# A change to a kernel

A Trainium2 kernel in Tile. Each change is traced through the code before it is run; then its result is given, and at the end why.

## The inputs

From the reference program:

~~~python
D_MODEL = 1024
BATCH = 1
SEQ = 256
DEPTH = 1
PLE_DIM = 256
D_POOL = 512
POOL_WINDOWS = (2, 4, 8, 16)
N_POOL_GROUPS = len(POOL_WINDOWS)
POOL_GROUP = D_POOL // N_POOL_GROUPS
D_ATTN = D_MODEL - D_POOL
N_HEADS = 8
HEAD_DIM = D_ATTN // N_HEADS
MOBA_BLOCK = 256
MOBA_TOPK = 3
Q_CHUNK = 32
NUM_BUCKETS = 32
MAX_DISTANCE = 128
D_FF = 2816
CONV_WIDTH = 3
EPS = 1e-6
D_IN = D_POOL + 3 * D_ATTN
DEPTH_2 = 2
N_MEM = 256
N_MIXERS = 3
HEAD_DIM_2 = 64
MIX_HEADS = 12
MIX_WIDTH = MIX_HEADS * HEAD_DIM_2
XA_HEADS = 4
XA_WIDTH = XA_HEADS * HEAD_DIM_2
OUT_IN = MIX_WIDTH + XA_WIDTH
ROPE_THETA = 500000.0
ROT_DIM = HEAD_DIM_2 // 4
LN_EPS = 1e-5
RMS_EPS = 1e-6
DEEPNORM_ALPHA = (2.0 * DEPTH_2) ** 0.25
DEEPNORM_BETA = (8.0 * DEPTH_2) ** -0.25
NSA_KV_HEADS = 4
NSA_GROUP = MIX_HEADS // NSA_KV_HEADS
NSA_KV_WIDTH = NSA_KV_HEADS * HEAD_DIM_2
CMP_LEN = 32
CMP_STRIDE = 16
CMP_HIDDEN = 128
SEL_BLOCK = 64
SEL_TOPK = 16
WINDOW = 512
NSA_QBLOCK = 32
MLA_Q_RANK = 256
def setup_inputs(seed=0):
    out = dict(first_inputs(seed))
    for name, value in second_inputs(seed + 1).items():
        if name != "x":
            out[name + "_2"] = value
    return out
def setup_inputs(seed=0):
    import zlib
    import numpy as np
    out = dict(_drawn_inputs(seed))
    spreads = {}
    factors = {'conv_b': 3.584,
     'nsa_cmp_pe_2': 6.227,
     'mla_q_norm_2': 8.0,
     'mla_kv_norm_2': 8.0,
     'moe_b_grp_2': 6.314,
     'moe_b_exp_2': 8.0}
    for name, (base, spread) in spreads.items():
        noise = np.random.default_rng([zlib.crc32(name.encode()), seed]).standard_normal(out[name].shape)
        drawn = base * np.exp(spread * noise) if base else spread * noise
        out[name] = __import__('jax').numpy.asarray(drawn.astype(out[name].dtype))
    for name, factor in factors.items():
        out[name] = (out[name] * factor).astype(out[name].dtype)
    return out
~~~

## The kernel

This version passes the check below. Parts that the changes do not touch are left out, as marked.

~~~python
import bisect
import math
from contextlib import ExitStack, contextmanager
import numpy as np
import concourse.bass as bass
import concourse.tile as tile
from concourse import mybir
from concourse.bass import ds
F32 = mybir.dt.float32
F32R = mybir.dt.float32r
BF = mybir.dt.bfloat16
I32 = mybir.dt.int32
# ... lines 13 to 15 left out
S = 256
D = 1024
# ... lines 18 to 20 left out
def _columns(parts):
    at, c = {}, 0
    for name, a in parts:
        at[name] = (c, c + a.shape[1])
        c += a.shape[1]
    return at, np.ascontiguousarray(np.concatenate([a for _, a in parts], 1).astype(np.float32))
# ... lines 27 to 31 left out
def _constants():
    p = np.arange(128)
    causal = np.where(p[None, :] <= p[:, None], 0.0, NEG)
    before = (p[:, None] < p[None, :]).astype(np.float32)
# ... lines 36 to 42 left out
    fn = (np.float32(500000.0) ** (-np.arange(0, 16, 2, dtype=np.float32) / np.float32(16))).astype(np.float32)
    fm = (np.float32(10000.0) ** (-np.arange(0, 32, 2, dtype=np.float32) / np.float32(32))).astype(np.float32)
    for m in range(128):
        j = m % 64
        if j < 16:
            inv_n[m], sgn_n[m], rot_n[m] = fn[j % 8], (-1.0 if j < 8 else 1.0), 1.0
# ... lines 49 to 64 left out
    at, blob = _columns([
# ... lines 66 to 72 left out
    return at, blob, buckets
# ... lines 74 to 76 left out
def _layout(i):
# ... lines 78 to 80 left out
    for l in range(2):
        rb[:20, l] = np.concatenate([f("moe_b_grp_2")[l], f("moe_b_exp_2")[l]])
        w = np.concatenate([f("moe_w_grp_2")[l], f("moe_w_exp_2")[l]], 1)
        rw.append(w.reshape(8, 128, 20).transpose(1, 0, 2).reshape(128, 160))
    pe = f("nsa_cmp_pe_2")[0].reshape(2, 16, 128).transpose(2, 0, 1).reshape(128, 32)
    at, vecs = _columns([
# ... lines 87 to 91 left out
    a = {
        "cblob": CBLOB, "buckets": BUCKETS, "vecs": vecs,
        "x": f("x")[0], "xT": f("x")[0].T, "pT": f("p")[0, 0].T, "memT": f("mem_2")[0].T,
        "positions": f("positions_2").astype(np.int32), "rel_bias": f("rel_bias"),
        "rbrow": rb[:20].T, "rows": np.concatenate([f("g_mix_post"), f("g_ffn_post"), f("ln_g_2").reshape(4, D), f("ln_b_2").reshape(4, D)], 0),
        "w_in": f("w_in")[0], "w_pool": f("w_pool")[0], "w_out": f("w_out")[0], "w_up": f("w_up")[0],
        "w_down": f("w_down")[0], "w_ple": f("w_ple")[0], "w_ple_gate": f("w_ple_gate")[0],
        "nsa_w_in": f("nsa_w_in_2")[0], "cmp_w1": f("nsa_cmp_w1_2")[0], "mla_w_in": f("mla_w_in_2")[0],
        "mla_w_uq": f("mla_w_uq_2")[0], "mla_w_ukv": f("mla_w_ukv_2")[0], "mem_w_kv": f("mem_w_kv_2"),
        "w_out2": f("w_out_2"), "moe_w_gate": f("moe_w_gate_2"), "moe_w_up": f("moe_w_up_2"),
        "moe_w_down": f("moe_w_down_2"),
    }
    return {k: np.ascontiguousarray(v) for k, v in a.items()}, at
class Tile:
    def __init__(self, kind, size, room, dt=F32):
        self.kind, self.size, self.room, self.dt, self.log = kind, size, room, dt, []
# ... lines 108 to 117 stand in the diff
    def __getattr__(self, op):
        return lambda *a, **k: self.plan.record([(self, op, a, k)])
class Plan:
    HOP = 0.2
    SAME = {"DVE": 0.13, "ACT": 0.15, "POOL": 0.06, "PE": 0.0, "SP": 0.0}
# ... lines 123 to 128 stand in the diff
    UNIT = 256
# ... lines 130 to 136 stand in the diff
        self.tensor, self.vector = Engine(self, "PE", nc.tensor), Engine(self, "DVE", nc.vector)
# ... lines 138 to 153 stand in the diff
        self.placed.append(Tile(kind, size, room, dt))
        dims, step = [[size, 128]], size
# ... lines 156 to 170 stand in the diff
                self.spans[key] = self.tc.nc.alloc_sbuf_tensor_at(
                    f"span{len(self.spans)}", [128, t.room * self.UNIT], F32, offset=self.arena_at + t.base * 4)
            whole = self.spans[key]
        n = whole.shape[1]
# ... lines 175 to 181 stand in the diff
        if t is None:
            return None, 0
        if t.size == 0:
            return t, 1
        key = (t.size, offset, tuple(tuple(x) for x in ap.ap))
        if key not in self.cells:
            p0, np_ = offset // t.size, ap.ap[0][1]
            off = np.array([offset % t.size])
            for s, n in ap.ap[1:]:
                off = (off[:, None] + s * np.arange(n if s else 1)[None, :]).ravel()
            row = 0
            for c in np.unique(off * 64 // t.size):
                row |= 1 << int(c)
            bits = 0
            for b in range(p0 // 32, (p0 + np_ - 1) // 32 + 1):
                bits |= row << (64 * b)
# ... lines 198 to 200 left out
    def cost(eng, op, a, k):
        n = a[0].free_size()
        psum = any(isinstance(x, bass.AP) and x.space == bass.MemoryType.PSUM for x in a)
        if op.startswith("dma"):
            return 1.0 if eng == "POOL" else 0.06
        if eng == "PE":
            moving = a[2] if op == "matmul" else a[1]
            passes = 2 if op == "transpose" else 4 if moving.dtype == F32 else 1
            half = a[0].shape[0] <= 64 and n > 128
# ... lines 210 to 212 left out
        held = sum(isinstance(x, bass.AP) and x.free_size() == 1 for x in (a[2:4] if op == "tensor_scalar" else a[2:3]))
        if eng == "ACT":
            held = sum(isinstance(k.get(x), bass.AP) for x in ("scale", "bias"))
            return (0.052 if psum else 0.094) + 0.00083 * n + 0.093 * held + (0.34 if "accum_out" in k else 0.0)
        if eng == "POOL":
            return {"memset": 0.04 + 0.00104 * n, "tensor_copy": 0.12 + 0.0034 * n,
                    "tensor_scalar": 0.33 + 0.00083 * n if held else 0.15 + 0.0034 * n}.get(op, 0.15 + 0.0021 * n)
        fast = op in ("tensor_copy", "tensor_scalar") and not psum
        return 0.069 + (0.061 * held if op in ("tensor_scalar", "scalar_tensor_tensor") else 0.0) + (0.00052 if fast else 0.00104) * n
    def record(self, alts, reads=None, writes=None, name="ALL", cost=2.0, fn=None):
        if fn is None:
            _, op, a, k = alts[0]
            writes = [a[0]] + ([k["accum_out"]] if "accum_out" in k else [])
            reads = [x for x in list(a[1:]) + [v for n, v in k.items() if n != "accum_out"] if isinstance(x, bass.AP)]
        g = self.joint
        if g is None or not g:
            o = Op(len(self.ops), len(self.ops))
            self.ops.append(o)
            if g is not None:
                g.append(o)
            if fn is not None:
                o.alts = [(name, cost, [fn])]
# ... lines 235 to 241 stand in the diff
            o = g[0]
            (e, n, a, k), = alts
            en, c, calls = o.alts[0]
            assert e.name == en
            calls.append((e.real, n, a, k))
            o.alts[0] = (en, c + self.cost(e.name, n, a, k), calls)
        for aps, wr in ((reads, False), (writes, True)):
            for ap in aps:
                t, bits = self.area(ap)
                if t is None:
                    continue
                keep = []
                for p, w, b in t.log:
                    if b & bits and (w or wr) and p is not o:
                        o.deps.add(p)
                    if not (wr and b & ~bits == 0 and p is not o):
                        keep.append((p, w, b))
                if not any(p is o and w == wr and bits & ~b == 0 for p, w, b in keep):
                    keep.append((o, wr, bits))
                t.log = keep
                if t not in o.tiles:
                    o.tiles.append(t)
        return o
    @contextmanager
    def group(self):
        self.joint = []
        yield
        self.joint = None
    @contextmanager
    def filler(self, later=10 ** 6):
        self.later = later
        yield
        self.later = 0
    def either(self, *alts):
        return self.record(list(alts))
    def order(self):
# ... lines 278 to 284 stand in the diff
        version = dict.fromkeys(total, 0)
        kinds = {}
        for o in reversed(ops):
            for d in o.deps:
                d.rank = min(d.rank, o.rank)
        for o in ops:
            o.left = len(o.deps)
            for d in o.deps:
                d.succ.append(o)
            for t in o.tiles:
                if t.first is None:
# ... lines 296 to 302 stand in the diff
        for p, u in use.items():
            assert u.max() <= total[p], (p, int(u.max()), int(u.argmax()))
        engines = ["PE", "DVE", "ACT", "POOL", "SP", "ALL"]
        free = {e: 0.0 for e in engines}
        cand = {e: [] for e in engines}
        front, wire, out, now = 0, 0.0, [], 0.0
        ranks = sorted((o.rank, o.pos) for o in ops)
        lead = 0
        def offer(o):
            for e, _, _ in o.alts:
                bisect.insort(cand[e], (o.rank, o.pos, o))
        for o in ops:
            if o.left == 0:
                offer(o)
        def place(p, r, taken_p, at):
            if p != "arena":
                ok = np.flatnonzero(~taken_p)
                if not len(ok):
                    return None
                i = ok[np.argmin(when[p][ok])]
                return when[p][i], int(i)
            m = len(taken_p) // r
            busy = taken_p[:m * r].reshape(m, r).any(1)
            late = when[p][:m * r].reshape(m, r).max(1)
            ok = np.flatnonzero(~busy)
            if not len(ok):
                return None
            late = np.maximum(late[ok], at)
            keys = [-ok if r < 8 else ok]
            for size in (8, 4, 2):
                if size > r:
                    q = -(-len(taken_p) // size)
                    part = np.append(taken_p, np.ones(q * size - len(taken_p), bool)).reshape(q, size).any(1)
                    keys.append(~part[ok * r // size])
            i = np.lexsort(keys + [late])[0]
            return late[i], int(ok[i]) * r
        def room(o, at):
            new = [t for t in o.tiles if t.kind and not t.live]
            if not new:
                return 0.0, []
            far = o.rank > ranks[lead][0] + self.CLOSE and o.pos > front + self.HEAD
            key = (far, front) + tuple(version[space(t)] for t in new)
            if o.bad == key:
                return None
            need = {}
            for t in new:
                need[space(t)] = need.get(space(t), 0) + t.room
            for t in new:
                p = space(t)
                if t.first > front and (use[p][front:t.first] > total[p] - need[p] - self.MARGIN.get(p, 0)).any():
                    o.bad = key
                    return None
                if far and t.kind in self.FAR:
                    if t.kind in ("ps", "tiny"):
                        full = (~taken[p]).sum() - need[p] < self.FAR[t.kind]
                    else:
                        full = kinds.get(t.kind, 0) >= self.FAR[t.kind]
                    if full:
                        o.bad = key
                        return None
            spots, time = [], 0.0
            marks = {p: taken[p].copy() if len(new) > 1 or far else taken[p] for p in need}
            for t in new:
                p = space(t)
                s = place(p, t.room, marks[p], at)
                if s is None:
                    o.bad = key
# ... lines 370 to 373 left out
                spots.append((t, s[1]))
            if far and "arena" in need:
                left = ~marks["arena"]
                if left.sum() < o.spare or left[:len(left) // 8 * 8].reshape(-1, 8).all(1).sum() < 2:
                    o.bad = key
                    return None
            return time, spots
        def near(o, e):
            return max([t + self.HOP for b in o.tiles if b.kind == "ps" for x, t in b.ends.items() if x != e], default=0.0)
        ticks = {}
        def stream(s, c):
            while c > 1e-9:
                i = int(s / self.TICK + 1e-9)
                rate = 1.0 if ticks.get(i - 1, 0.0) >= 0.375 * self.TICK else 0.5
                use = min((i + 1) * self.TICK - s, c / rate)
                ticks[i] = ticks.get(i, 0.0) + use * rate
                s, c = s + use, c - use * rate
            return s
        while len(out) < n:
            best = None
            for e in engines:
                picks, low = [], None
                f = max(free.values()) if e == "ALL" else free[e]
                for _, _, o in cand[e][:self.LOOK]:
                    s = max(f, o.ready)
                    if best is not None and s >= best[0] or low is not None and s > low + self.NEAR:
                        continue
                    r = room(o, s)
                    if r is None:
                        continue
                    s = max(s, r[0], near(o, e))
                    if o.bytes:
                        s = max(s, wire - self.QUEUE)
                    picks.append((s, o.rank, o, r[1]))
                    if low is None or s < low:
                        low = s
                    if s <= f:
                        break
                if not picks:
                    continue
                s, _, o, spots = min((q for q in picks if q[0] <= low + self.NEAR), key=lambda q: q[1])
                if best is None or s < best[0]:
                    best = (s, e, o, spots)
            if best is None:
                print("STUCK front", front, "lead", ranks[lead], "t", max(free.values()), {p: (~v).sum() for p, v in taken.items()}, kinds)
                for e in engines:
                    for _, _, q in cand[e][:6]: print(" ", e, q.rank, q.pos, q.alts[0][2][0][1:2] if not callable(q.alts[0][2][0]) else "fn", q.bad, [(t.kind, t.live, t.room, t.first, t.last) for t in q.tiles if t.kind], [int(use[space(t)][front:t.first].max()) for t in q.tiles if t.kind and not t.live and t.first > front])
# ... lines 421 to 426 stand in the diff
                    free[x] = end
            else:
                free[e] = end
            if o.bytes:
                wire = max(wire, end + 1.3) + o.bytes * 2.778e-6
                end = wire + 0.9
            o.done, o.end = True, end
            for a in o.alts:
                cand[a[0]].remove((o.rank, o.pos, o))
            for t, i in spots:
                p = space(t)
                t.live, t.base = True, i * {"arena": self.UNIT, "tiny": 16, "ps": 0}[p]
                t.at = i
                taken[p][i:i + t.room] = True
                kinds[t.kind] = kinds.get(t.kind, 0) + 1
# ... lines 442 to 444 left out
            for t in o.tiles:
                t.left -= 1
                t.end = max(t.end, end)
                t.ends[e] = end
                if t.left == 0 and t.kind:
                    p = space(t)
                    taken[p][t.at:t.at + t.room] = False
                    when[p][t.at:t.at + t.room] = t.end + self.HOP
                    kinds[t.kind] -= 1
                    use[p][front:t.last + 1] -= t.room
                    version[p] += 1
            while front < n and ops[front].done:
                front += 1
            while lead < n - 1 and ops[ranks[lead][1]].done:
                lead += 1
            for q in o.succ:
                q.left -= 1
                lag = self.SAME.get(e, self.HOP) if all(a[0] == e for a in q.alts) and not o.bytes else self.HOP
                q.ready = max(q.ready, end + lag)
                if q.left == 0:
                    offer(q)
            out.append((s, e, c, o, calls))
        self.out = out
        return out
    def emit(self):
        real = self.real
        for _, _, _, _, calls in self.order():
            for call in calls:
                if callable(call):
                    call()
                else:
                    eng, op, a, k = call
                    getattr(eng, op)(*[real(x) for x in a], **{n: real(x) for n, x in k.items()})
ARENA = 190
TINY = 64
class K:
    def __init__(self, es, tc, A, vat, dbg):
# ... lines 482 to 491 stand in the diff
        return self.nc.tile(shape, dt, "mid")
    def sml(self, shape=(S,), dt=F32):
        return self.nc.tile(list(shape), dt, "sml")
# ... lines 495 to 501 stand in the diff
        return self.nc.stay(self.dram.tile(shape, F32, name=name), 0)
    def hilo(self):
        return self.big([8, S], F32R), self.big([8, S], F32R)
    def load(self, src, shape):
        t = self.big(shape)
        self.nc.sync.dma_start(t, src)
        return t
    def chunk(self, w, r0, nr, c0, ncol):
        return self.load(w[r0:r0 + nr, c0:c0 + ncol].rearrange("(k p) f -> p k f", p=128), [nr // 128, ncol])
    def c(self, name):
        a, b = CAT[name]
        return self.cst[:, a:b]
    def v(self, name, i=None, n=1):
        a, b = self.vat[name]
        return self.vecs[:, a:b] if i is None else self.vecs[:, a + i:a + i + n]
# ... lines 517 to 519 left out
    def row_bcast(self, row):
        t = self.nc.tile([D], F32, "row")
        r = self.A["rows"][row:row + 1, :]
        self.nc.sync.dma_start(t, bass.AP(tensor=r.tensor, offset=r.offset, ap=[[0, 128], [1, D]]))
# ... lines 524 to 547 left out
    def split(self, src, shape):
        t = self.nc.tile([2] + shape, F32R, "fill" if self.nc.later >= 10 ** 6 else "ws")
# ... lines 550 to 556 left out
    def rsqrt(self, v):
        nc = self.nc
        i, t, a = self.tiny(1, I32), self.tiny(), self.tiny()
# ... lines 560 to 562 left out
        for _ in range(3):
            r = self.tiny()
# ... lines 565 to 568 left out
    def rms_r(self, s0, s1, r2=None):
        nc = self.nc
        m = self.tiny()
        if s1 is not None:
            nc.vector.tensor_add(m, s0, s1)
            s0 = m
        if r2 is not None:
# ... lines 576 to 579 left out
        if r2 is not None:
            q = self.tiny()
# ... lines 582 to 599 left out
    def feat_tile(self, w, h, evac):
        p = self.ps()[:, :S]
        for kk in range(2):
            wv = self.split(w[:, 4 * kk:4 * kk + 4], [4] + list(w.shape[2:]))
# ... lines 604 to 608 left out
    def tok256(self, w, c0, h, evac):
        wc = self.chunk(w, 0, D, c0, 256)
        ps = [self.ps()[:, :256] for _ in range(2)]
# ... lines 612 to 626 left out
    def tok512(self, w, c0, h, ks=range(8), late=False):
        Y = [self.ps(), self.ps()]
        wait = []
        for n, k in enumerate(ks):
# ... lines 631 to 634 left out
            if late and n >= 4:
                wait.append((k, wv))
# ... lines 637 to 642 left out
    def trans(self, x, t, n, h, gain=None):
# ... lines 644 to 651 left out
        if gain is None:
# ... lines 653 to 658 left out
    def attend(self, score, spans, scale, coef=None, bias=None):
# ... lines 660 to 663 left out
        for qt in range(2):
            nk, Pq = spans[qt], P[qt]
            nm, sm = self.tiny(2), self.tiny(2)
            sv = score(qt)
            if bias is not None:
# ... lines 669 to 678 left out
            if coef is not None:
# ... lines 680 to 695 left out
    def pv_causal(self, o, vs, pt, start=True, stop=True):
        mm = self.nc.tensor.matmul
        for s in range(2):
            mm(o[64 * s:64 * s + 64, :S], vs[s][:, 0], pt[s][:, 0:2], start=start, stop=False)
        for s in range(2):
            mm(o[64 * s:64 * s + 64, 128:S], vs[s][:, 1], pt[s][:, 2], start=False, stop=stop)
    def halves(self, s):
        return slice(64 * s, 64 * s + 64)
    def setup(self):
        nc, A = self.nc, self.A
        n = A["vecs"].shape[1]
        self.vecs = self.stay([128, n], "vecs")
        nc.sync.dma_start(self.vecs[:, :16], A["vecs"][:, :16])
        self.cst = self.stay([128, CBLOB.shape[1]], "cst")
        self.ident = self.c("ident")
        self.ones = self.stay([128, 128], "ones")
# ... lines 712 to 717 stand in the diff
        nc.sync.dma_start(self.vecs[:, 16:], A["vecs"][:, 16:])
        r = A["rbrow"]
        nc.sync.dma_start(self.rb, bass.AP(tensor=r.tensor, offset=r.offset, ap=[[0, 128], [20, 2], [1, 20]]))
        nc.gpsimd.memset(self.ones, 1.0)
        for t, s in ((self.identb, self.ident), (self.causalb, self.c("causal")), (self.befb, self.c("before")), (self.onesb, self.ones)):
            nc.vector.tensor_copy(t, s)
    def routers(self):
        nc = self.nc
        rw = self.v("rw").rearrange("p (l k n) -> p l k n", l=2, k=8)
        for l in range(2):
            p = self.ps()
            with nc.group():
                for k in range(8):
                    nc.tensor.matmul(p[:, :20], self.v("ln_b", 16 * l + k).to_broadcast([128, 128]), rw[:, l, k], start=(k == 0), stop=(k == 7))
            nc.vector.tensor_add(self.rb[:, l], self.rb[:, l], p[:, :20])
            nc.vector.tensor_mul(rw[:, l], rw[:, l], self.v("ln_g", 16 * l, 8).unsqueeze(2).to_broadcast([128, 8, 20]))
    def relative_bias(self):
# ... lines 735 to 747 left out
        nc.sync.dma_start(rev, bass.AP(tensor=scr.tensor, offset=scr.offset, ap=[[1, 128], [384, 8], [1, S]]))
# ... lines 749 to 768 left out
    def pool_mix(self, g, u, mixT):
        nc = self.nc
        w_ = 2 << g
        cur, width = u[:, g], 1
        while width < w_:
# ... lines 774 to 778 left out
        nc.vector.tensor_mul(cur[:, :w_ - 1], cur[:, :w_ - 1], self.cst[:, f:f + w_ - 1])
        pl = self.sml()
        nc.vector.scalar_tensor_tensor(pl, cur, 1.0 / w_, u[:, g], op0=OP.mult, op1=OP.subtract)
# ... lines 782 to 786 left out
    def block1(self):
# ... lines 788 to 790 left out
        xT, w0 = self.big([8, S]), self.big([8, 256])
        xTs = A["xT"].rearrange("(k p) t -> p k t", p=128)
        w0s = W[:, 512:768].rearrange("(k p) f -> p k f", p=128)
        for a in range(0, 8, 2):
            nc.sync.dma_start(xT[:, a:a + 2], xTs[:, a:a + 2])
# ... lines 796 to 799 left out
        for k in range(8):
            g = self.v("g_mix_pre", k)
            self.scaled(h[0][:, k], xT[:, k], g)
            nc.vector.scalar_tensor_tensor(h[1][:, k], xT[:, k], g, h[0][:, k], op0=OP.mult, op1=OP.subtract)
# ... lines 804 to 809 left out
        for t in range(2):
            ss, dump = self.tiny(), self.mid([D])
            nc.scalar.activation(dump, x[:, t], AF.Square, accum_out=ss)
            r_tok.append(self.rms_r(ss, None))
# ... lines 814 to 857 left out
        for t in range(2):
            ss, dump = [self.tiny() for _ in range(4)], self.mid([512])
# ... lines 860 to 871 left out
            r2s.append(r2)
# ... lines 873 to 875 left out
    def mlp(self, x, h, r2s, R2):
# ... lines 877 to 881 left out
        def down(c, a):
            wd = self.chunk(A["w_down"], 256 * c, 256, 0, D)
            last = []
            for j in range(2):
                for n in range(2):
                    wv = self.split(wd[:, j, n * 512:n * 512 + 512], [512])
                    if c == 10:
                        last.append((j, n, wv))
# ... lines 890 to 894 left out
        before = None
        for c in range(11):
            a = self.mid([2, 2, S], F32R)
            ge = []
            def gate(j, p):
# ... lines 900 to 906 left out
                ge.append(cv)
# ... lines 908 to 912 left out
            if before is not None:
# ... lines 914 to 929 left out
        for t in range(2):
            ss, dump = [self.tiny() for _ in range(2)], self.mid([512])
# ... lines 932 to 952 left out
    def rope_tables(self):
# ... lines 954 to 958 left out
        nc.sync.dma_start(pi, bass.AP(tensor=p.tensor, offset=p.offset, ap=[[0, 128], [1, S]]))
        nc.vector.tensor_copy(pf, pi)
        half_pi = self.tiny()
# ... lines 962 to 982 left out
        rot, nrot = self.c("rot_n"), self.tiny()
# ... lines 984 to 1024 left out
    def compressed(self, W, h):
        nc, A = self.nc, self.A
        blk, w1 = [], []
        for i, c0 in ((0, 768), (1, 1024)):
# ... lines 1029 to 1039 left out
            blk.append(bt)
            w1.append(self.chunk(A["cmp_w1"][i], 0, 2048, 0, 128))
# ... lines 1042 to 1080 left out
    def compressed_probs(self, c, q, kcz, gates, PcT):
        nc = self.nc
        for qt in range(2):
# ... lines 1084 to 1088 left out
            sc, mx, sm = self.sml([6, 16]), self.tiny(6), self.tiny(6)
            bc = lambda n: self.c(n)[:, qt * 16:qt * 16 + 16].unsqueeze(1).to_broadcast([128, 6, 16])
            over = lambda a: a.unsqueeze(2).to_broadcast([128, 6, 16])
            nc.vector.tensor_add(sc, p[:, :96].rearrange("p (h n) -> p h n", h=6), bc("cmpneg"))
            nc.vector.tensor_reduce(mx, sc, axis=AX.X, op=OP.max)
            nc.vector.tensor_sub(sc, sc, over(mx))
# ... lines 1095 to 1100 left out
            nc.vector.tensor_mul(sc, sc, over(sm))
# ... lines 1102 to 1104 left out
    def nsa(self, x):
# ... lines 1106 to 1126 left out
        with nc.filler(self.LATE):
# ... lines 1128 to 1130 left out
            q.append(self.queries(1, W, h))
# ... lines 1132 to 1155 left out
    def nsa_pair(self, j, c, q, kall, gates, PcT, vb, vs, mixT):
        nc = self.nc
        PTs, heads = [], []
        for s in range(2):
            hd = 2 * j + s
            i = hd - 6 * c
            kv = hd // 3
            heads.append((i, kv))
# ... lines 1164 to 1172 left out
            PTs.append(self.attend(score, (128, 256), 0.125, coef=lambda qt: gates[:, qt, hd, 1:3]))
        o = self.ps()
        with nc.group():
            for s, (i, kv) in enumerate(heads):
                nc.tensor.matmul(o[64 * s:64 * s + 64, :S], vb[:96, c, i], PcT[:96], start=True, stop=False)
            for b in range(2):
                self.pv_causal(o, [vs[:, b, :, kv * 64:kv * 64 + 64] for _, kv in heads], [PTs[s][:, b] for s in range(2)],
# ... lines 1180 to 1194 left out
    def moments(self, xs, eps):
        nc = self.nc
        st, mv, ve, nm = self.tiny(12), self.tiny(2), self.tiny(), self.tiny()
# ... lines 1198 to 1201 left out
        r = self.rsqrt(ve)
        nc.vector.tensor_scalar(nm, mv[:, 0:1], r, -1.0, op0=OP.mult, op1=OP.mult)
        return mv[:, 0:1], r, nm
    def ln_gained(self, i, F, done):
        nc, x = self.nc, self.x
        g, b = self.row_bcast(2 + i), self.row_bcast(6 + i)
        m = [self.moments(F[t], 1e-5 / ALPHA ** 2) for t in range(2)]
        for n in range(2):
            ns = slice(n * 512, n * 512 + 512)
            for t in range(2):
                (mean, r, nm), xs = m[t], x[:, t, ns]
                if n == 0:
                    nc.vector.scalar_tensor_tensor(xs, F[t][n], mean, g[:, ns], op0=OP.subtract, op1=OP.mult)
                    nc.vector.scalar_tensor_tensor(xs, xs, r, b[:, ns], op0=OP.mult, op1=OP.add)
                else:
                    nc.scalar.activation(xs, F[t][n], AF.Identity, scale=r, bias=nm)
# ... lines 1218 to 1224 stand in the diff
        for t in range(2):
            for n in range(2):
                ns = slice(n * 512, n * 512 + 512)
                self.tt(x[:, t, ns], x[:, t, ns], g[:, ns], OP.mult)
                self.tt(x[:, t, ns], x[:, t, ns], b[:, ns], OP.add)
    def moe(self, l):
        nc, A, x = self.nc, self.A, self.x
        nc.spare = self.MOE_SPARE
        gi = (l * 2) * 8
        lng = lambda k: self.v("ln_g", gi + k)
        lnb = lambda k: self.v("ln_b", gi + k)
        xT, xh, xl = self.big([8, S]), self.big([2, D], F32R), self.big([2, D], F32R)
        rw = self.v("rw")[:, 160 * l:160 * l + 160].rearrange("p (k n) -> p k n", k=8)
        pl = self.ps()
        for t in range(2):
            ts_ = slice(t * 128, t * 128 + 128)
            for n in range(2):
# ... lines 1242 to 1246 left out
                self.copy(xT[:, 4 * n:4 * n + 4, ts_], p.rearrange("p (k q) -> p k q", k=4))
                with nc.group():
                    for k in range(4 * n, 4 * n + 4):
                        nc.tensor.matmul(pl[:, t * 20:t * 20 + 20], xT[:, k, ts_], rw[:, k], start=(k == 0), stop=(k == 7))
# ... lines 1251 to 1266 left out
        gsel, sel = self.tiny(8), self.sml([8, 4])
# ... lines 1268 to 1270 left out
        selb = self.stay([128, 2, 16], "selb%d" % l, BF)
# ... lines 1272 to 1279 left out
        pos = self.sml([2, 16])
        nc.vector.scalar_tensor_tensor(pos, p[:, :32].rearrange("p (t e) -> p t e", t=2), 1.0, sel, op0=OP.add, op1=OP.mult)
        nc.vector.tensor_scalar(pos, pos, -1.0, None, op0=OP.add)
# ... lines 1283 to 1291 left out
        w, gate, s2 = self.sml([2, 16]), self.sml([2, 16]), self.tiny(4).rearrange("p (a t) -> p a t", a=2)
# ... lines 1293 to 1302 left out
        cnt, over = self.tiny(), self.tiny(1, I32)
        nc.vector.tensor_reduce(cnt, p[:, 32:48], axis=AX.X, op=OP.max)
        nc.vector.tensor_scalar(over, cnt, float(CAP), None, op0=OP.is_gt)
        slots = self.c("slots").unsqueeze(1).to_broadcast([128, 4, CAP])
        F = [[self.ps() for _ in range(2)] for _ in range(2)]
        for pr in range(8):
            h = pr % 2
            if h == 0:
                Sq, xq = self.sml([2, 256], F32R), self.mid([8, 256])
                for t in range(2):
                    nc.vector.tensor_tensor(Sq[:, t].rearrange("p (e c) -> p e c", e=4), slots,
                                            pos[:, t, 2 * pr:2 * pr + 4].unsqueeze(2).to_broadcast([128, 4, CAP]), op=OP.is_equal)
# ... lines 1315 to 1334 left out
            ST, gw = self.sml([S], F32R), self.tiny()
# ... lines 1336 to 1340 left out
            for w_ in ("moe_w_gate", "moe_w_up"):
                p = self.ps()
                for c in range(2):
                    ws_ = [self.chunk(A[w_][l, 2 * pr + e], 512 * c, 512, 0, 512) for e in range(2)]
# ... lines 1345 to 1351 left out
                gu.append(p)
            hd, hT = self.nc.tile([512], F32, "mid"), self.nc.tile([4, 128], F32, "mid")
            nc.scalar.activation(hd, gu[0], AF.Silu)
            nc.vector.scalar_tensor_tensor(hd, hd, gw, gu[1], op0=OP.mult, op1=OP.mult)
            p = self.ps()
            with nc.group():
                for k in range(4):
                    nc.tensor.transpose(p[:, k * 128:k * 128 + 128], hd[:, k * 128:k * 128 + 128], self.ident)
            self.copy(hT, p.rearrange("p (k c) -> p k c", k=4))
            yp = [self.ps() for _ in range(2)]
            for c in range(2):
                wd = [self.chunk(A["moe_w_down"][l, 2 * pr + e], 256 * c, 256, 0, D) for e in range(2)]
                for kk in range(2):
                    k = 2 * c + kk
                    with nc.group():
                        for n in range(2):
                            for e in range(2):
                                nc.tensor.matmul(yp[n][self.halves(e)], hT[:, k, self.halves(e)],
                                                 wd[e][:, kk, n * 512:n * 512 + 512], start=(k == 0), stop=(k == 3))
            yh, yl = self.mid([2, 512], F32R), self.mid([2, 512], F32R)
            for n in range(2):
                self.put_split(yp[n], yh[:, n], yl[:, n])
            for t in range(2):
                st = ST[:, t * 128:t * 128 + 128]
                with nc.group():
# ... lines 1377 to 1382 stand in the diff
                self.overflow(l, xT, gate, pos, over)
            if pr == 2:
# ... lines 1385 to 1391 stand in the diff
        nc, tc = plan.nc, self.tc
        og = self.sml([16, 2])
# ... lines 1394 to 1403 stand in the diff
                    nc.vector.tensor_scalar(xT_[:, k], xT_[:, k], self.v("ln_g", 16 * l + k), self.v("ln_b", 16 * l + k), op0=OP.mult, op1=OP.add)
                with tc.For_i(0, 16) as e:
                    nc.vector.tensor_copy(oge_, og_[:, ds(e, 1)].rearrange("p e t -> p (e t)"))
                    for i, w in enumerate(("moe_w_gate", "moe_w_up")):
                        for k in range(8):
                            nc.gpsimd.dma_start(w_[k % 2], A[w][l].rearrange("e d f -> (e d) f")[ds(e * D + k * 128, 128), :])
                            for t in range(2):
                                nc.tensor.matmul(ps[2 * i + t], xT_[:, k, t * 128:t * 128 + 128], w_[k % 2], start=(k == 0), stop=(k == 7))
                    for t in range(2):
                        nc.scalar.activation(hd_[:, t], ps[t], AF.Silu)
                        nc.vector.scalar_tensor_tensor(hd_[:, t], hd_[:, t], oge_[:, t:t + 1], ps[2 + t], op0=OP.mult, op1=OP.mult)
                    for t in range(2):
                        for k in range(4):
                            nc.tensor.transpose(ps[t][:, k * 128:k * 128 + 128], hd_[:, t, k * 128:k * 128 + 128], self.ident)
                        nc.vector.tensor_copy(hT_[:, 4 * t:4 * t + 4], ps[t].rearrange("p (k c) -> p k c", k=4))
                    for n in range(2):
                        ns = slice(n * 512, n * 512 + 512)
                        for k in range(4):
                            nc.gpsimd.dma_start(w_[k % 2], A["moe_w_down"][l].rearrange("e f d -> (e f) d")[ds(e * 512 + k * 128, 128), ns])
                            for t in range(2):
# ... lines 1424 to 1430 stand in the diff
            ns = slice(n * 512, n * 512 + 512)
            self.nc.sync.dma_start(out[t * 128:t * 128 + 128, ns], x[:, t, ns])
        self.ln_gained(3, F, done)
    def mla(self, F):
        nc, A, x = self.nc, self.A, self.x
        h = self.hilo()
        self.ln_gained(1, F, lambda t, n: self.trans(x, t, n, h))
        W = A["mla_w_in"]
        cT, cL = self.mid([3, S], F32R), self.mid([3, S], F32R)
        sq = self.mid([3, S])
        def lat(i, p, gain):
            nc.scalar.activation(sq[:, i], p, AF.Square)
            self.scaled(cT[:, i], p, gain)
            nc.vector.scalar_tensor_tensor(cL[:, i], p, gain, cT[:, i], op0=OP.mult, op1=OP.subtract)
        wkv = [self.chunk(W, 512 * r, 512, 256, 160) for r in range(2)]
# ... lines 1446 to 1469 left out
        kall = [self.mid([4, S]) for _ in range(3)]
# ... lines 1471 to 1477 left out
        def factor(tiles, dim):
            p, r = self.ps(), self.sml()
            with nc.group():
                for i in tiles:
                    nc.tensor.matmul(p[:, :S], self.ones, sq[:, i], start=(i == tiles[0]), stop=(i == tiles[-1]))
# ... lines 1483 to 1487 left out
        r_kv, p = self.tiny(2), self.ps()
# ... lines 1489 to 1493 left out
        v = [self.mid([2, 6, 64]) for _ in range(2)]
        for hb in range(2):
            wv = self.split(wu[:, 0, 6 * hb:6 * hb + 6], [6, 64])
            for i in range(3):
# ... lines 1498 to 1501 left out
                hd = 6 * hb + 2 * i
                nc.vector.tensor_mul(kall[hd // 4][:64, hd % 4:hd % 4 + 2], p[:64].rearrange("p (s q) -> p s q", s=2),
# ... lines 1504 to 1515 left out
        def queries(hb):
# ... lines 1517 to 1531 left out
            q.append(qt)
# ... lines 1533 to 1559 left out
def body(tc, A, out, vat, dbg=None, stage=9):
    with ExitStack() as es:
# ... lines 1562 to 1573 left out
        elif stage == 3:
# ... lines 1575 to 1579 left out
        k.nc.emit()
def kernel(**inputs):
# ... lines 1582 to 1586 left out
    A = {k: nc.dram_tensor(f"in_{k}_dram", v.shape, mybir.dt.from_np(v.dtype), kind="ExternalInput").ap()
         for k, v in lay.items()}
    out = nc.dram_tensor("out_0_dram", (S, D), F32, kind="ExternalOutput").ap()
# ... lines 1590 to 1593 left out
~~~

## The check

Each version is built for the chip and then run in the instruction-level simulator with its race detector on. The run must end, and the outputs must be finite and agree with the reference within bounds. A version can fail by a data race, a semaphore race, a deadlock, NaN or inf, wrong values, a read of memory that it has not written, or a refusal by the build. The simulator fills memory that was never written with NaN and refuses most reads of bytes that still belong to an earlier tile. Tile gives a tile its slot at its first write; tiles of one tag take their slots in the order in which the code first writes them, while other ready work may be reordered; a deadlock over slots is found when the kernel is built.

## Change 1, to the kernel above

~~~diff
--- before.py
+++ after.py
@@ -108,10 +108,10 @@
         self.first = self.last = self.base = None
         self.left, self.end, self.live, self.ends = 0, 0.0, False, {}
 class Op:
-    __slots__ = ("alts", "pos", "rank", "deps", "succ", "left", "ready", "tiles", "done", "end", "bad", "bytes", "spare")
+    __slots__ = ("alts", "pos", "rank", "deps", "succ", "left", "ready", "tiles", "done", "end", "bad", "bytes", "spare", "warm")
     def __init__(self, pos, rank):
         self.pos, self.rank, self.alts, self.deps, self.succ, self.tiles = pos, rank, [], set(), [], []
-        self.left, self.ready, self.done, self.end, self.bad, self.bytes = 0, 0.0, False, 0.0, None, 0
+        self.left, self.ready, self.done, self.end, self.bad, self.bytes, self.warm = 0, 0.0, False, 0.0, None, 0, False
 class Engine:
     def __init__(self, plan, name, real):
         self.plan, self.name, self.real = plan, name, real
@@ -123,6 +123,7 @@
     NEAR = 0.05
     LOOK = 80
     QUEUE = 3.0
+    GAP = 0.6
     TICK = 10.24 / 3
     CLOSE = 60
     HEAD = 10
@@ -130,7 +131,7 @@
     SPARE = 28
     MARGIN = {"arena": 8}
     FAR = {"ps": 2, "ws": 5, "row": 0, "tiny": 12}
-    def __init__(self, tc, arena, tiny):
+    def __init__(self, tc, arena, tiny, banks):
         nc = tc.nc
         self.arena_at, self.spans = nc.sbuf_base - arena.shape[1] * 4, {}
         self.tc, self.nc, self.arena, self.tiny = tc, nc, arena, tiny
@@ -138,16 +139,15 @@
         self.scalar, self.gpsimd = Engine(self, "ACT", nc.scalar), Engine(self, "POOL", nc.gpsimd)
         self.sync = Engine(self, "SP", nc.sync)
         self.ops, self.named, self.placed, self.joint, self.cells, self.later, self.spare = [], {}, [], None, {}, 0, self.SPARE
-        self.units, self.tinies, self.banks = arena.shape[1] // self.UNIT, tiny.shape[1] // 16, 8
+        self.warm, self.idle = True, None
+        self.units, self.tinies, self.banks = arena.shape[1] // self.UNIT, tiny.shape[1] // 16, banks
+        self.virtual = {arena.tensor.name, tiny.tensor.name, banks[0].tensor.name}
     def stay(self, t, size=None):
         self.named[t.tensor.name] = Tile(None, int(np.prod(t.shape[1:])) if size is None else size, 0)
         return t
-    def bank(self, t):
-        self.named[t.tensor.name] = Tile("ps", 512, 1)
-        return t
     def tile(self, shape, dt, kind):
         size = int(np.prod(shape))
-        if kind == "tiny":
+        if kind in ("tiny", "ps"):
             room = 1
         else:
             room = next(r for r in (1, 2, 4, 8) if r * self.UNIT >= size)
@@ -156,15 +156,18 @@
         for n in shape:
             step //= n
             dims.append([step, n])
-        ap = bass.AP(tensor=(self.tiny if kind == "tiny" else self.arena).tensor, offset=len(self.placed) << 24, ap=dims)
+        whole = {"tiny": self.tiny, "ps": self.banks[0]}.get(kind, self.arena)
+        ap = bass.AP(tensor=whole.tensor, offset=len(self.placed) << 24, ap=dims)
         return ap if dt == F32 else ap.bitcast(dt)
     def real(self, x):
-        if not isinstance(x, bass.AP) or x.tensor.name not in (self.arena.tensor.name, self.tiny.tensor.name):
+        if not isinstance(x, bass.AP) or x.tensor.name not in self.virtual:
             return x
         t = self.placed[(x.offset >> 24) - 1]
         row, at = divmod(x.offset & (1 << 24) - 1, t.size)
         if t.kind == "tiny":
             whole, at = self.tiny.tensor, at + t.base
+        elif t.kind == "ps":
+            whole = self.banks[t.at].tensor
         else:
             key = (t.base, t.room, t.dt)
             if key not in self.spans:
@@ -175,7 +178,7 @@
         ap = bass.AP(tensor=whole, offset=row * n + at, ap=[[n, x.ap[0][1]]] + [list(d) for d in x.ap[1:]])
         return ap if x.dtype == F32 else ap.bitcast(x.dtype)
     def area(self, ap):
-        if ap.offset >> 24:
+        if ap.tensor.name in self.virtual:
             t, offset = self.placed[(ap.offset >> 24) - 1], ap.offset & (1 << 24) - 1
         else:
             t, offset = self.named.get(ap.tensor.name), ap.offset
@@ -235,7 +238,7 @@
             else:
                 o.alts = [(e.name, self.cost(e.name, n, a, k), [(e.real, n, a, k)]) for e, n, a, k in alts]
                 o.rank += self.later
-                o.spare = self.spare
+                o.spare, o.warm = self.spare, self.warm
                 if alts[0][1].startswith("dma"):
                     o.bytes, o.rank = a[0].size() * 4, o.pos
         else:
@@ -278,7 +281,7 @@
         ops = self.ops
         n = len(ops)
         space = lambda t: t.kind if t.kind in ("ps", "tiny") else "arena"
-        total = {"ps": self.banks, "tiny": self.tinies, "arena": self.units}
+        total = {"ps": len(self.banks), "tiny": self.tinies, "arena": self.units}
         use = {p: np.zeros(n + 1, np.int32) for p in total}
         when = {p: np.zeros(c) for p, c in total.items()}
         taken = {p: np.zeros(c, bool) for p, c in total.items()}
@@ -296,7 +299,7 @@
                     t.first = o.pos
                 t.last = o.pos
                 t.left += 1
-        for t in self.placed + [t for t in self.named.values() if t.kind]:
+        for t in self.placed:
             if t.first is not None:
                 use[space(t)][t.first:t.last + 1] += t.room
         self.peak = {p: int(u.max()) for p, u in use.items()}
@@ -421,6 +424,15 @@
             assert best is not None, "nothing can go on"
             s, e, o, spots = best
             _, c, calls = next(a for a in o.alts if a[0] == e)
+            if e == "PE" and o.warm and self.idle is not None and s - free[e] > self.GAP:
+                at = free[e]
+                rest = np.flatnonzero(~taken["ps"] & (when["ps"] <= at))
+                while len(rest):
+                    i = int(at / self.TICK + 1e-9)
+                    if at + (0.22 if ticks.get(i - 1, 0.0) >= 0.375 * self.TICK else 0.44) > s - 0.1:
+                        break
+                    out.append((at, e, 0.215, Op(o.pos, o.rank), [self.idle(rest[0])]))
+                    at = stream(at, 0.215) + 0.003
             end = stream(s, c) if e == "PE" else s + c
             if e == "ALL":
                 for x in engines:
@@ -482,10 +494,10 @@
         self.es, self.tc, self.A, self.vat, self.dbg = es, tc, A, vat, dbg
         pool = lambda n, b, **k: es.enter_context(tc.tile_pool(name=n, bufs=b, **k))
         self.keep, self.dram = pool("keep", 1), pool("dram", 1, space=bass.MemoryType.DRAM)
-        self.psum = pool("ps", 8, space=bass.MemoryType.PSUM)
+        psum = pool("ps", 1, space=bass.MemoryType.PSUM)
         tiny = self.keep.tile([128, TINY * 16], F32, name="tiny")
         arena = tc.nc.alloc_sbuf_tensor("arena", [128, ARENA * Plan.UNIT], F32).ap()
-        self.nc = Plan(tc, arena, tiny)
+        self.nc = Plan(tc, arena, tiny, [psum.tile([128, 512], F32, name="ps%d" % i) for i in range(8)])
     def big(self, shape, dt=F32):
         return self.nc.tile(shape, dt, "big")
     def mid(self, shape, dt=F32):
@@ -495,7 +507,7 @@
     def tiny(self, n=1, dt=F32):
         return self.nc.tile([16], dt, "tiny")[:, :n]
     def ps(self):
-        return self.nc.bank(self.psum.tile([128, 512], F32, name="ps", tag="ps"))
+        return self.nc.tile([512], F32, "ps")
     def stay(self, shape, name, dt=F32):
         return self.nc.stay(self.keep.tile(shape, dt, name=name))
     def scratch(self, shape, name):
@@ -712,6 +724,11 @@
         self.bfs = self.stay([128, 4, 128], "bfs", BF)
         self.identb, self.causalb, self.befb, self.onesb = (self.bfs[:, i] for i in range(4))
         self.rb = self.stay([128, 2, 20], "rb")
+        busy = self.keep.tile([128, 512], BF, name="busy")
+        nc.nc.gpsimd.memset(busy, 0.0)
+        def idle(bank):
+            return lambda: nc.nc.tensor.matmul(nc.banks[bank], busy[:, :128], busy, start=True, stop=True)
+        nc.idle = idle
     def setup2(self):
         nc, A = self.nc, self.A
         nc.sync.dma_start(self.cst, A["cblob"])
@@ -1218,7 +1235,7 @@
                     nc.vector.tensor_mul(xs, xs, g[:, ns])
                     self.tt(xs, xs, b[:, ns], OP.add)
                 done(t, n)
-    MOE_SPARE = 12
+    MOE_SPARE = 28
     def gained(self, i):
         x = self.x
         g, b = self.row_bcast(2 + i), self.row_bcast(6 + i)
@@ -1377,6 +1394,7 @@
                     for n in range(2):
                         nc.tensor.matmul(F[t][n], st, yh[:, n], start=(pr == 0), stop=False)
                         nc.tensor.matmul(F[t][n], st, yl[:, n], start=False, stop=(pr == 7))
+            nc.warm = False
             if pr == 0:
                 self.gained(2 * l)
             if pr == 1:
@@ -1385,7 +1403,7 @@
                 for t in range(2):
                     for n in range(2):
                         nc.tensor.matmul(F[t][n], self.ident, x[:, t, n * 512:n * 512 + 512], start=False, stop=False)
-        nc.spare = nc.SPARE
+        nc.spare, nc.warm = nc.SPARE, True
         return F
     def overflow(self, l, xT, gate, pos, over):
         plan, A, x = self.nc, self.A, self.x
@@ -1394,10 +1412,10 @@
         plan.vector.scalar_tensor_tensor(og.rearrange("p e t -> p t e"), pos, CAP - 0.5, gate, op0=OP.is_gt, op1=OP.mult)
         oge, hd, hT = self.tiny(2), self.mid([2, 512]), self.mid([8, 128])
         wt = [self.sml([512]) for _ in range(2)]
-        ps = [self.ps() for _ in range(4)]
+        banks = [self.ps() for _ in range(4)]
         def emit():
             xT_, og_, x_, oge_, hd_, hT_ = (plan.real(a) for a in (xT, og, x, oge, hd, hT))
-            w_ = [plan.real(a) for a in wt]
+            w_, ps = [plan.real(a) for a in wt], [plan.real(a) for a in banks]
             rv = nc.values_load(plan.real(over)[0:1, 0:1], min_val=0, max_val=1)
             with tc.If(rv > 0):
                 for k in range(8):
@@ -1424,7 +1442,7 @@
                                 nc.tensor.matmul(ps[2 + t], hT_[:, 4 * t + k], w_[k % 2], start=(k == 0), stop=(k == 3))
                         for t in range(2):
                             nc.vector.scalar_tensor_tensor(x_[:, t, ns], ps[2 + t], 1.0, x_[:, t, ns], op0=OP.mult, op1=OP.add)
-        plan.record(None, [xT, og, over, x], [x, xT, oge, hd, hT] + wt + ps, fn=emit)
+        plan.record(None, [xT, og, over, x], [x, xT, oge, hd, hT] + wt + banks, fn=emit)
     def finish(self, F, out):
         x = self.x
         def done(t, n):
~~~

### Trace

1. The hunks in order.
 - `Op` gains a slot `warm`, False by default.
 - `GAP = 0.6` is added, and `Plan.__init__` takes `banks`, a list.
 - `warm`, `idle` and `virtual` are set; `bank()` is removed; `tile` accepts kind "ps", one room of 512 columns.
 - `real` maps a "ps" tile to `self.banks[t.at]`; `area` decides by tensor name.
 - `record` stores `o.warm`; `total["ps"]` becomes `len(self.banks)`; `use` counts only `placed`.
 - `order` inserts idle PE matmuls into free banks.
 - `K.__init__` creates eight PSUM tiles `ps0`..`ps7` in a pool with one buffer; `ps()` returns a planned tile.
 - `setup` adds `busy`, a [128, 512] BF tile, its memset and the closure `idle`.
 - `MOE_SPARE` goes from 12 to 28; `moe` clears `nc.warm` after the first pair's `F` matmuls and sets it at the end.
 - `overflow` renames its four banks and resolves them inside `emit`.

2. PSUM space. Each `psum.tile([128, 512], F32, name="ps%d" % i)` takes 512 × 4 = 2048 bytes a partition, one bank. Eight make 16 KiB, exactly the eight 2 KiB banks per partition that the Trainium skill's page "PSUM — Partial Sum Buffer" gives. Would eight tiles in a pool with `bufs=1` share one slot? `keep` is also built with 1 buffer, and `stay` draws several live tiles from it by `name=name` alone (`vecs`, `cst`, `ones`, `rb`). Distinct names have distinct slots there, so they have them here. This closes.

3. The address of a planned bank. For the first tile `len(placed)` is 1 after the append, so the offset is 1 << 24 and dims are [[512, 128], [1, 512]]. A slice `o[64:128, :256]` has low offset 64 × 512 = 32768. `real` takes `placed[0]`, `divmod(32768, 512)` = (64, 0), sets `whole` to the chosen bank, n = 512, and rebuilds offset 64 × 512 with count 64. `p[:, 32:48]` gives row 0, at 32. Both are the former elements. `t.base` for "ps" is `i * 0`, but the code uses `t.at`, set to `i` beside it in placement, before `emit` calls `real`. The F32 path needs no bitcast. Whether an unseen line takes a 2-byte view of a bank cannot be told; the printed transposes into PSUM use the F32 `self.ident`.

4. Could `area` confuse an AP? `virtual` holds the arena, tiny and `ps0` names. Planned PSUM APs all carry `banks[0].tensor`, and the tile index comes from `offset >> 24`. The idle call uses `nc.banks[bank]`, but it goes to the real engine inside a callable and never enters `area`. Stay tiles and DRAM fall to `named.get`, as before.

5. Planning of banks. Does removing `self.named.values()` from the `use` loop lose anything? The only named tiles with a kind came from `bank()`; `stay` passes None. The `ps()` tiles now sit in `placed`, so `use["ps"]` counts the same. `total["ps"]` is 8 and `taken["ps"]` has eight entries. `space`, `near` and `FAR` still match the string "ps".

6. The idle loop. Take `free["PE"]` = 10.0 and s = 11.0: 1.0 > 0.6, so `at` = 10.0. If the previous tick is cold, 10.44 against 10.9 passes; `stream(10.0, 0.215)` runs at rate 0.5 within a tick and returns 10.43, then 10.433. Next 10.873 passes and `at` becomes 10.866. Next 11.306 exceeds 10.9, so the loop breaks after two. `at` rises by at least 0.218 a trip, so it always ends, and it stays below s. The tuple has five fields, `emit` unpacks five, and the closure is callable. `rest[0]` is a numpy integer, which indexes a list. The placeholder `Op` is neither in `ops` nor in anyone's dependencies, so it cannot disturb `left`.

7. Does an idle matmul overwrite live data? `rest` requires `~taken["ps"]`. A bank becomes untaken only when `t.left == 0`, so every reader and writer of that tile is already chosen. The last user's tuple is appended at the end of its own iteration, and idle tuples come in later iterations; thus readers are emitted first. The accumulators `F` remain taken from pair 0 to their last reads. If op `o` has itself been assigned bank `rest[0]`, its `taken` flag is set later, but idle tuples precede it in `out` on the same engine, and its first matmul with `start=True` overwrites.

8. Could a VectorE read still run on silicon while the idle matmul writes that bank? The PSUM page says two engines on one bank and quadrant at once raise a collision. The plan's times order nothing, but `ps0`..`ps7` are pool tiles, and Tile tracks accesses per tensor and inserts the write-after-read waits. Raw `bass.AP(tensor=...)` access to a pool tile already happens with `tiny`. The wait goes to an instruction earlier in emission order, so no cycle appears. Fixed tiles also remove slot rotation of PSUM.

9. Written bits. The idle matmul has `start=True`, which by the same page clears bits over the whole bank and its quadrants. That would hurt only an open group there; step 7 shows there is none.

10. `busy`: who writes it? `nc.nc.gpsimd.memset(busy, 0.0)` is issued while the plan is being recorded, before `k.nc.emit()`, to SBUF on GpSimd. Both matmul operands are BF, stationary 128 columns, moving 512, output 512 F32, one bank. It is traced ahead of every idle matmul and Tile adds the wait. Zeros give finite results.

11. SBUF. `busy` adds 512 × 2 = 1024 bytes. The arena is 190 × 1024 and `tiny` 4096, 194 KiB together; the widths of `cst` and `vecs` are left out, so the sum cannot be formed. The growth is small.

12. `overflow`. `banks` goes in the recorded writes, so the four tiles are live when `emit` runs, and `ps` is a list of real APs before `tc.If`. Indices `ps[2 * i + t]` reach 3. An "ALL" op never triggers idle work.

13. `MOE_SPARE` at 28: can it leave nothing to choose? The test is under `far`, which needs `o.pos > front + self.HEAD`; the op at `front` is exempt. Thus it only holds back early work. Fragmentation in the new order cannot be run by hand; 28 is already `SPARE` elsewhere.

14. Weighing. No certain fault was found. The riskiest new access is the idle write `nc.tensor.matmul(nc.banks[bank], ...)`, closed by `~taken["ps"]` with emission order and Tile's per-tensor tracking. Residual doubt lies in the extra 1 KiB and the altered arena packing, both a build refusal. The forecast is that the version passes.

Verdict before the run: it passes the check (chance of passing: 83 in 100).

### Result

The version produced NaN or inf.

~~~text
output 0 (1, 256, 1024): relative error nan (under 2e-2 is asked for); farthest at (0, 0, 0): nan for -1.2820744514465332; 262144 of 262144 elements are not finite
~~~

## Trying a fix

The message gives 262144 of 262144 elements not finite; with S = 256 and D = 1024 that is the whole output. `order` runs under `while len(out) < n:`, where `n = len(ops)`. Before the change each iteration appended one tuple, so the length counted placed operations. The new line `out.append((at, e, 0.215, Op(o.pos, o.rank), [self.idle(rest[0])]))` also lengthens `out`, so the loop stops with about as many real operations unplaced as idle matmuls were added. `emit` issues only that list. The late work is lost, including the `sync.dma_start` stores in `finish`; unwritten output reads as NaN. A repair must end the loop only when every operation is done. `front` already passes `n` exactly then, so testing it keeps the idle tuples in issue order and needs no second counter.

~~~diff
--- before.py
+++ after.py
@@ -393,5 +393,5 @@
                 s, c = s + use, c - use * rate
             return s
-        while len(out) < n:
+        while front < n:
             best = None
             for e in engines:
~~~

`front` starts at 0 and advances over `ops[front].done`, which only placed operations set, so it reaches `n` only when the output stores are in the list too. Each iteration still places one real operation, so the loop ends. The new risk is the tail that was never planned before: a full arena could trip "nothing can go on", and its idle writes were never raced. Free-bank selection and Tile's tracking make a pass likely. Chance of passing: 90 in 100.

The patched version passed the check.

The finite, agreeing output confirms the cause. The patch cures the fault: `front` counts only done operations, so idle matmuls and planned banks stay, and no order or overlap is given up. The cause says `front` "passes `n`"; it reaches `n` and stops there. No printed line needs the same mending. The `MOE_SPARE` hunk was not tested alone, and the patched version was not run on a chip.

## Why change 1 failed

The rule comes from the code: a loop that ends on a list's length needs a list that grows only by the work being counted. `order` has no other measure in its loop condition. Before the change every trip added exactly one entry, which was a real operation, and that alone made the test sound.

A chip would be harmed too: the instructions are absent from the program, so the output would probably be left unwritten. What it would then hold there was not run.

The trace in hindsight. Step 6 went wrong. It checked the tuple's five fields and stated that the placeholder `Op` "cannot disturb `left`", but assumed that appending to `out` has no other effect. `while len(out) < n:` stands in the printed kernel, and `n = len(ops)` stands in the diff's context lines at the head of `order`. In step 6's own example, two idle entries cost two real operations.

Step 14 named the idle write into PSUM as the riskiest access, while the danger was the entry's effect on the scheduler's count.

Step 6 is also wrong that the first idle matmul runs "within a tick": `TICK` is 10.24 / 3, so a boundary at 10.24 falls between 10.0 and 10.43, and 10.43 holds only if the tick before that boundary is cold as well. Its claim that `at` stays below s is not guaranteed either: the 0.22 estimate looks at one tick, and a matmul that crosses from a hot rate into a cold one can take up to about 0.43. That only shifts planned times.

Step 13 rightly calls the op at `front` exempt from the `far` tests. The `use` test skips it too, as its unplaced tiles have `t.first` equal to `front`; only `place` could still refuse it. The doubts left open in steps 13 and 14, 1 KiB of SBUF and arena packing, did not show: the patched version built, placed every operation and passed.

To carry over. When a change appends extra entries to a list, find every place that reads that list's length, above all a loop that takes the length as its measure of work done.
